# A change to a kernel

A Trainium2 kernel in raw Bass. Each change is traced through the code before it is run; then its result is given, and at the end why.

## The inputs

From the reference program:

~~~python
D_MODEL = 2048
BATCH = 1
SEQ = 256
DEPTH = 1
N_MEM = 256
D_MIX = D_MODEL
GROUP_W = D_MIX // 4
GLA_HEADS = 4
GLA_DV = GROUP_W // GLA_HEADS
GLA_DK = GLA_DV // 2
GLA_QK = GLA_HEADS * GLA_DK
GLA_V = GLA_HEADS * GLA_DV
GLA_RANK = 16
GLA_GATE_NORM = 16.0
GLA_CHUNK = 64
FNET_GROUPS = 4
FNET_CH = GROUP_W // FNET_GROUPS
HY_W = GROUP_W
HY_ORDER = 2
HY_BANDS = 16
HY_EMB = 2 * HY_BANDS + 1
HY_FFN = 64
HY_DECAY_SLOW = -math.log(1e-2) / 1.5
HY_DECAY_FAST = -math.log(1e-2) / 0.3
SC_W = GROUP_W
SHORT_W = 3
IN_SPLITS = (GLA_QK, GLA_QK, GLA_V, GLA_V, 2 * GLA_RANK, GROUP_W, 3 * HY_W, 3 * SC_W)
D_IN = 2 * GLA_QK + 2 * GLA_V + 2 * GLA_RANK + GROUP_W + 3 * HY_W + 3 * SC_W
XA_HEADS = 4
XA_HD = D_MODEL // XA_HEADS
D_FF = ((8 * D_MODEL // 3 + 255) // 256) * 256
EPS = 1e-6
DEPTH_2 = 2
CHUNK = 64
Q_BLOCK = 128
N_A = DEPTH_2 // 2
N_B = DEPTH_2 - N_A
CONV_E = D_MODEL
CONV_WIDTH = 31
DIFF_HEADS = 8
DIFF_HEAD_DIM = 128
DIFF_V = DIFF_HEADS * 2 * DIFF_HEAD_DIM
def setup_inputs(seed=0):
    out = dict(first_inputs(seed))
    for name, value in second_inputs(seed + 1).items():
        if name != "x":
            out[name + "_2"] = value
    return out
def setup_inputs(seed=0):
    import zlib
    import numpy as np
    out = dict(_drawn_inputs(seed))
    spreads = {}
    factors = {'gla_gk_b': 4.565,
     'gla_norm_g': 8.0,
     'hy_ffn_b1': 8.0,
     'hy_ffn_b2': 7.66,
     'hy_sin_freq': 8.0,
     'grp_norm_g': 3.203,
     'mem_norm_g': 8.0,
     'a_norm_g_2': 4.831,
     'a_dw_b_2': 2.892,
     'a_ln_g_2': 6.014,
     'a_ln_b_2': 6.394,
     'kv_norm_g_2': 5.857,
     'k_norm_g_2': 8.0,
     'b_norm_g_2': 6.071,
     'b_q_norm_g_2': 8.0,
     'b_subln_g_2': 8.0}
    for name, (base, spread) in spreads.items():
        noise = np.random.default_rng([zlib.crc32(name.encode()), seed]).standard_normal(out[name].shape)
        drawn = base * np.exp(spread * noise) if base else spread * noise
        out[name] = __import__('jax').numpy.asarray(drawn.astype(out[name].dtype))
    for name, factor in factors.items():
        out[name] = (out[name] * factor).astype(out[name].dtype)
    return out
~~~

## The kernel

This version passes the check below. Parts that the changes do not touch are left out, as marked.

~~~python
import math
import numpy as np
import concourse.bass as bass
from concourse import mybir
F32 = mybir.dt.float32
F32R = mybir.dt.float32r
U32 = mybir.dt.uint32
AF = mybir.ActivationFunctionType
AL = mybir.AluOpType
AX = mybir.AxisListType
P = 128
T = 256
# ... lines 13 to 23 left out
GAINS = [
    ("norm", "norm_g", 48, 0, 0), ("mem", "mem_norm_g", 16, 0, 48), ("anorm", "a_norm_g_2", 16, 0, 64),
    ("kvn", "kv_norm_g_2", 16, 0, 80), ("bn", "b_norm_g_2", 16, 0, 96), ("lng", "a_ln_g_2", 16, 0, 112),
    ("lnb", "a_ln_b_2", 16, 1, 0), ("dwb", "a_dw_b_2", 16, 1, 16), ("gla", "gla_norm_g", 1, 1, 32),
    ("grp", "grp_norm_g", 12, 1, 33), ("kn", "k_norm_g_2", 1, 1, 45), ("qn", "b_q_norm_g_2", 1, 1, 46),
# ... lines 29 to 39 left out
    def done(self, kind, *key, by=1):
        self.count[kind] = self.count.get(kind, 0) + by
        if self.counting:
            assert not key or (kind,) + key not in self.at, (kind, key)
            self.at[(kind,) + key] = self.count[kind]
        return self.sem(kind), by
    def landed(self, kind, *key):
        return self.done(kind, *key, by=16)
    def of(self, kind, *key):
        return self.sem(kind), 1 if self.counting else self.at[(kind,) + key]
# ... lines 50 to 58 left out
class Engine:
    def __init__(self, e):
        self.e, self.seen = e, {}
    def wait_ge(self, sem, value):
        if self.seen.get(sem.name, 0) < value:
            self.seen[sem.name] = value
            self.e.wait_ge(sem, value)
# ... lines 66 to 81 left out
    def reduce(self, o, i, op, **kw):
        return self.e.tensor_reduce(o, i, AX.X, op, **kw)
# ... lines 84 to 93 left out
class Ring:
    def __init__(self, signals, banks):
        self.signals, self.banks, self.held, self.at = signals, banks, [], {}
    def take(self, key, freed_by):
        n = len(self.held)
        self.held.append(freed_by)
        self.at[key] = n % len(self.banks)
        free = self.held[n - len(self.banks)] if n >= len(self.banks) else None
        return self.ap(key), self.signals.of(*free) if free else (self.signals.sem("w_used"), 0)
# ... lines 103 to 112 left out
def build_program(nc, I, C, out):
    S = Signals(nc)
    done, landed, of, now = S.done, S.landed, S.of, S.now
# ... lines 116 to 124 left out
    TMP = at("TMP", 116, [1024])
# ... lines 126 to 170 left out
    EX, PT = TMP[:, 0:512], TMP[:, 512:1024]
# ... lines 172 to 188 left out
    MROW = TMP[0:1, 768:1024]
    banks = [nc.alloc_psum_tensor(f"ps{i}", [P, 512], F32) for i in range(8)]
    pairs = [(banks[0], banks[1]), (banks[2], banks[3])]
    pa, pb = Ring(S, banks[4:6]), Ring(S, banks[6:8])
    columns = {"free": 8}
    def cols(name, n):
        if name not in columns:
            columns[name] = ST[:, columns["free"]:columns["free"] + n]
            columns["free"] += n
            assert columns["free"] <= 256
        return columns[name]
# ... lines 200 to 203 left out
    def mixgain(k):
        return gain("gla") if k < 4 else gain("grp", k - 4)
    def diff_exps(n):
        a = GC[:, 2:4, :] if n % 2 == 0 else TMP[:, 0:512].rearrange("p (m c) -> p m c", m=2)
        return a
    def diff_turned(n):
        return GC[:, 4, :] if n % 2 == 0 else TMP[:, 512:768]
# ... lines 211 to 216 left out
    lam = cols("lam", 4)
    sg = cols("sg", 2)
    chunks, number = [], {}
    def plan(name, by, W, c0, w=512, r0=0, kt=16, order=None):
        number[name] = len(chunks)
        W = I[W]
        W = W[0] if len(W.shape) == 3 else W
        chunks.append((by, W, c0, w, r0, kt, order or list(range(0, kt, 4 if w == 512 else 16))))
    for name, by, c0, w in (("g", "act", 1024, 512), ("scb", "act", 3616, 512), ("hy0", "act", 2080, 512),
                            ("hy1", "act", 2592, 512), ("hy2", "act", 3104, 512), ("scc", "act", 4128, 512),
                            ("sch", "dve", 4640, 512), ("qk", "act", 0, 512), ("lr", "dve", 1536, 32),
# ... lines 228 to 234 stand in the diff
        plan(("xq", i), "act", "w_xq", i * 512)
    for i in range(4):
        plan(("xo", i), "act", "w_xo", i * 512)
    for a, b in ((0, 6), (6, 11)):
        for i in range(a, b):
            plan(("gate", i), "act", "w_gate_up", i * 512)
            plan(("up", i), "dve", "w_gate_up", DFF + i * 512)
        for i in range(4):
            plan(("down", a, i), "dve" if a == 0 else "act", "w_down", i * 512, r0=a * 512, kt=(b - a) * 4)
    for i in range(4):
        plan(("cb", i), "act", "a_w_in_2", D + i * 512)
        plan(("ca", i), "dve", "a_w_in_2", i * 512)
    for i in range(4):
        plan(("cz", i), "act", "a_w_in_2", 2 * D + i * 512)
    for i in range(4):
        plan(("co", i), "act", "a_w_out_2", i * 512)
    for i in range(4):
        plan(("dk", i), "dve", "w_kv_2", i * 512)
    for i in range(4):
        plan(("dv", i), "act", "w_kv_2", (4 + i) * 512)
    for i in range(4):
        plan(("dq", i), "dve", "b_w_in_2", i * 512)
    for i in range(4):
# ... lines 258 to 264 stand in the diff
            for name in names:
                _, W, c0, w, r0, kt, order = chunks[number[name]]
                per, ks = (4, 2) if w == 512 else (16, 16)
                k = order[m]
                src = W[r0 + k * P:r0 + (k + per) * P, c0:c0 + w].rearrange("(k p) c -> p k c", p=P)
                for j in range(per // ks):
                    ends[name] = len(halves) + 1
                    line.append((name, m * (per // ks) + j, (m + 1) * per == kt and (j + 1) * ks == per))
                    halves.append((len(pieces), j * ks * w, ks, w))
                pieces.append((src, per, w))
    for name in number:
        if name in TOGETHER:
            plan_pieces((name, TOGETHER[name]))
        elif name not in TOGETHER.values():
# ... lines 279 to 298 left out
    def evicted(name):
        by = chunks[number[name]][0]
        return of("evict_" + by, number[name])
    def evict(name):
        by = chunks[number[name]][0]
        return done("evict_" + by, number[name])
    def mixslice(i):
        return MIX[:, :, i * 512:(i + 1) * 512]
    def nat(buf):
        return lambda t, k: buf[:, t, k * P:(k + 1) * P]
    def heads(ap, c=128):
# ... lines 310 to 315 stand in the diff
    def put_each(name, j, steps):
        for n, step in enumerate(steps):
            if step:
                put(name, j + n, step)
    def ahead(h):
        return min(h + min(3, h // 2), len(halves) - 1)
    put("g", -1, ("x1T", 0))
    put_each("g", 0, [("x1T", k) for k in range(2, 16, 2)])
    put("g", 7, ("sine", 1))
    put_each("scb", 0, [("x1sq", 0), ("sine", 2), ("x1sq", 1), ("g_out",)])
    put_each("scb", 2, [("decay", 0), None, ("window", 0, 0), ("window", 0, 1), ("decay", 1), ("window", 1, 0)])
    put_each("scb", 5, [("filter", 0, 0), ("filter", 0, 1)])
    put_each("scb", 6, [("hf", 0, 0), ("hf", 0, 1)])
    put_each("hy0", 0, [("window", 1, 1), ("ED", 0, 1), ("spectrum", 0), ("combine", 0)])
    put("hy0", 0, ("ED", 0, 0))
    put_each("hy0", 4, [("filter", 1, 0), ("filter", 1, 1)])
    put_each("hy0", 5, [("hf", 1, 0), ("hf", 1, 1), ("ED", 1, 1)])
    put("hy0", 6, ("ED", 1, 0))
    put_each("hy1", 0, [("spectrum", 1), ("combine", 1)])
    put("hy1", 3, ("tables",))
    for n, i in (("hy1", 0), ("hy2", 1), ("scc", 2), ("qk", 3)):
        put_each(n, 3, [("short", i, s) for s in range(3)])
    put("scc", 0, ("fold", 0, 0))
    put("scc", 2, ("fold", 0, 1))
    put_each("scc", 6, [("back", 0, 0), ("back", 0, 1)])
    put("sch", 2, ("fold", 1, 0))
    put("sch", 4, ("fold", 1, 1))
    put("sch", 7, ("back", 1, 0))
    put_each("qk", 0, [("back", 1, 1), ("norm", 2), ("rdiag",), ("rows",)])
# ... lines 345 to 370 stand in the diff
    for h in range(4):
        n = ("xq", h + 1) if h < 3 else ("xo", 0)
        put(n, 0, ("qxT", h))
        for s, j in (("att", 1), ("attT", 3 if h < 3 else 2), (("atto", 0), 5 if h < 3 else 3), (("atto", 1), 6 if h < 3 else 4)):
            put(n, j, (s, h) if isinstance(s, str) else (s[0], h, s[1]))
    for i in range(4):
        n = ("xo", i + 1) if i < 3 else ("gate", 0)
        put_each(n, 0, [("x3T", 4 * i), ("x3T", 4 * i + 2)])
    for i in range(11):
        put(("down", 0, 0) if i == 5 else ("down", 6, 0) if i == 10 else ("gate", i + 1), 0, ("ffT", i))
    for i in range(4):
        n = ("down", 6, i + 1) if i < 3 else ("cb", 0)
        put_each(n, 0, [("x4T", 4 * i), ("x4T", 4 * i + 2)])
    put_each(("cb", 0), 2, [("x4scale", 0), ("x4scale", 1), ("x4sq", 0), ("x4sq", 1), ("x4r",)])
    conv_slots = [(n, i) for i in range(4) for n in ("cb", "ca")] + [("cz", i) for i in range(4)]
    conv_slots = [(n, j) for n in conv_slots for j in range(8)]
    START, PACE = 18, 9.1
    def conv_put(slot, *steps):
        put(*conv_slots[int(slot)], *steps)
# ... lines 390 to 397 left out
        conv_put(pair_end(q), ("centre", q) if q > 1 else ("copy", q))
        if q < 6:
            conv_put(max(pair_end(q) + 1, 16 * ((q + 2) // 2) + 18), ("tap0", q + 2))
    conv_put(pair_end(1) + 1, ("provisional",))
    conv_put(pair_end(1) + 2, ("centre", 0), ("centre", 1))
    conv_put(pair_end(1) + 4, ("square", 0), ("square", 1), ("add", 1))
    for q in range(2, 7):
        conv_put(pair_end(q) + 1, ("square", q))
        conv_put(pair_end(q) + 2, ("add", q))
    for i in range(3):
        conv_put(8 * i + 73, ("zT", i))
# ... lines 409 to 415 stand in the diff
    out_put(94, ("normal", 1), ("gate_z", 0), ("y_hi", 0), ("y_lo", 0))
    out_put(95, ("silu_y", 1), ("gate_z", 1), ("y_hi", 1), ("y_lo", 1))
    out_put(97, ("zT", 3))
    for q in range(2, 8):
        out_put(92 + 2 * q, ("normal", q), ("silu_y", q))
        out_put(93 + 2 * q, ("gate_z", q), ("y_hi", q), ("y_lo", q))
    put_each(("co", 1), 6, [("x5T", 0), ("x5T", 2)])
    for i in range(1, 4):
        n = ("co", i + 1) if i < 3 else ("dk", 0)
        put_each(n, 0, [("x5T", 4 * i), ("x5T", 4 * i + 2)])
    put_each(("dk", 0), 2, [("x5bT", k) for k in range(0, 12, 2)])
    put_each(("dk", 1), 0, [("x5bT", 12), ("x5bT", 14)])
    for i in range(4):
        put(("dk", i + 1) if i < 3 else ("dv", 0), 3, ("dkT", i))
    diff_slots = [(("dq", i), j) for i in range(4) for j in range(8)] + [(("dz", i), j) for i in range(4) for j in range(8)]
    diff_slots += [(("do", 0), j) for j in range(8)]
    def diff_put(slot, *steps):
        put(*diff_slots[slot], *steps)
# ... lines 434 to 437 left out
        for lag, what in ((7, "dscale"), (6, "dsquare"), (5, "do"), (4, "dcopy"), (3, "dt"), (2, "dp"), (1, "dexp"), (0, "ds")):
# ... lines 439 to 445 left out
    def pe_program(engine):
        e = Engine(engine)
        def turn(key, freed_by, src):
            b, free = pa.take(key, freed_by)
# ... lines 450 to 454 left out
        def turn_nat(stage, k, buf):
            turn((stage, k), ("T_lo", stage, k), lambda t, j: buf[:, t, (k + j) * P:(k + j + 1) * P])
# ... lines 457 to 459 left out
        def filters(o, t):
            e.wait_ge(*of("sine", 2))
            e.wait_ge(*of("d_hw3", 0))
            for half in range(2):
                b, free = pa.take(("filter", o, t, half), ("filter", o, t, half))
# ... lines 465 to 468 left out
        def spectrum(o):
            e.wait_ge(*of("ED", o, 1))
            e.wait_ge(*of("d_fd", 2))
            for part, ring, kind in ((0, pa, "pa"), (1, pb, "pb")):
                for t in range(2):
                    b, free = ring.take(("spectrum", o, part, t), ("spectrum", o, part))
# ... lines 475 to 477 left out
        def fold(o, a):
            ring, kind = (pa, "pa") if a == 0 else (pb, "pb")
            e.wait_ge(*(of("short", 0, 2) if o == 0 else of("back", 0, 1)))
            for j in (a, 2 + a):
                b, free = ring.take(("fold", o, j), ("fold", o, a))
# ... lines 483 to 486 left out
        def back(o, t):
            b, free = pb.take(("back", o, t), ("back", o, t))
# ... lines 489 to 495 left out
        def gates(d):
            b, free = pa.take(("gates", d), ("gate_min", d))
# ... lines 498 to 502 left out
            i.then_inc(*done("pa", ("gates", d)))
        def scores(d):
            e.wait_ge(*of("decayed", d, "ks"))
            for par in range(2):
                b, free = pa.take(("scores", d, par), ("score", d, par))
# ... lines 508 to 515 left out
                i.then_inc(*done("pa", ("scores", d, par)))
        def states(d):
            order = (0, 1, 2) if d == 0 else (3, 2, 1)
            e.wait_ge(*of("kn", d))
            e.wait_ge(*evicted("v"))
            for par in range(2):
                b, free = pb.take(("states", d, par), ("state", d))
                e.wait_ge(*free)
                for h in range(4):
                    for n, c in enumerate(order):
# ... lines 526 to 530 left out
                i.then_inc(*done("pb", ("states", d, par)))
        def gla_out(s):
            b, free = pb.take(("glao", s), ("gla_scaled", s))
            e.wait_ge(*free)
            e.wait_ge(*of("state", 1))
            e.wait_ge(*of("score", 1, 1))
            groups = [[], []]
            for h in range(4):
                for c in (2 * s, 2 * s + 1):
                    half = slice((c % 2) * 64, (c % 2) * 64 + 64)
                    hp = slice((h % 2) * 64, (h % 2) * 64 + 64)
                    o = b[half, h * 128:(h + 1) * 128]
                    n = (h % 2) * T + ((h // 2) * 2 + c // 2) * 64
                    src = slice((h // 2) * T + c * 64, (h // 2) * T + c * 64 + 64)
                    v = VV[half, c // 2, h * 128:(h + 1) * 128]
                    groups[c % 2] += [(c % 2, o, SCORE[0][half, n:n + 64], v), (c % 2, o, SCORE[1][half, n:n + 64], v)]
                    if c > 0:
                        groups[h % 2].append((c % 2, o, QE[0][hp, src], STATE[0][hp, h // 2, c - 1, :]))
                    if c < 3:
                        groups[h % 2].append((c % 2, o, QE[1][hp, src], STATE[1][hp, h // 2, 2 - c, :]))
            begun = set()
            for c, o, l, r in groups[0]:
                i = e.matmul(o, l, r, c not in begun, False)
                begun.add(c)
            i.then_inc(*done("gla_group", s))
            e.wait_ge(*of("gla_group", s))
            for c, o, l, r in groups[1]:
                i = e.matmul(o, l, r, c not in begun, False)
# ... lines 559 to 568 stand in the diff
            for s in range(2):
                i = e.matmul(b[:, :], FU[:, s, g * 128:(g + 1) * 128], FC[:, s, :], s == 0, s == 1)
# ... lines 571 to 576 stand in the diff
                e.matmul(o, buf[:, s * P:(s + 1) * P], CC[:, 0, :], True, False)
                i = e.matmul(o, buf[:, T + s * P:T + (s + 1) * P], CC[:, 1, :], False, True)
            i.then_inc(*done("pb", ("fy", g)))
        def attend(h):
            b, free = pa.take(("att", h), ("att_exp", h))
            e.wait_ge(*free)
            e.wait_ge(*of("qxT", 4 * h + 2))
            e.wait_ge(*of("xkT", 14))
            for t in range(2):
                for j in range(4):
                    i = e.matmul(b[:, t * T:(t + 1) * T], QX[:, 4 * h + j, t * P:(t + 1) * P], XK[:, 4 * h + j, :], j == 0, j == 3)
            i.then_inc(*done("pa", ("att", h)))
        def attend_out(h, q):
            k = 4 * h + 2 * q
            b, free = pb.take(("atto", k), ("T_lo", "xo", k))
# ... lines 592 to 605 left out
        def stats_part():
            b, free = pa.take(("stats_part",), ("stats_part", 0))
# ... lines 608 to 610 left out
        def stats():
            b, free = pa.take(("stats",), ("variance", 2))
# ... lines 613 to 616 left out
        def stats_spread():
            b, free = pb.take(("statsT",), ("normalised", 7))
# ... lines 619 to 624 left out
            pb.take(("y",), ("T_lo", "y", 10))
        def diff_scores(n):
            h, t = n // 2, n % 2
            nk = P * (t + 1)
            b, free = pa.take(("ds", n), ("diff_exp", n))
# ... lines 630 to 639 left out
        def diff_turn(n):
            t = n % 2
            b, free = pa.take(("dt", n), ("diff_T", n))
# ... lines 643 to 647 left out
        def diff_out(n):
            h, t = n // 2, n % 2
            b, free = pb.take(("do", n), ("diff_o", n))
# ... lines 651 to 656 left out
        def step(what, *a):
            k = a[0] if a else None
            if what == "sine":
                b, free = pa.take(("sine", k), ("sine", k))
# ... lines 661 to 668 left out
            elif what == "spread":
                b, free = pa.take(("spread",), ("lambda", "all"))
# ... lines 671 to 673 left out
                e.matmul(b[:, 0:1], ONE[0:1, :], lam[0:1, 3:4], True, True).then_inc(*done("pa", ("spread",)))
# ... lines 675 to 686 left out
            elif what == "rows":
                b, free = pa.take(("rows",), ("rows", 0))
# ... lines 689 to 693 left out
            elif what == "gates":
                gates(k)
            elif what == "kn":
                e.wait_ge(*of("decayed", k, "kd"))
                turn(("kn", k), ("kn", k), lambda p_, s: KD[k][:, p_ * T + s * P:p_ * T + (s + 1) * P])
            elif what == "scores":
                scores(k)
            elif what == "states":
                states(k)
            elif what == "glao":
                gla_out(k)
            elif what == "fnet1":
                fnet1(k)
            elif what == "fnet2":
                fnet2(k)
            elif what == "mixT":
                e.wait_ge(*(of("gla_o", 1) if k < 4 else of("normed", k // 4)))
                turn_nat("mix", k, MIX)
# ... lines 712 to 722 left out
            elif what == "attT":
                e.wait_ge(*of("att_p", k))
                turn(("attT", k), ("att_T", k), lambda t, mt: EX[:, t * T + mt * P:t * T + (mt + 1) * P])
# ... lines 726 to 730 left out
            elif what == "ffT":
                e.wait_ge(*evicted(("up", k)))
                for q in (0, 2):
                    turn(("ff", 4 * k + q), ("T_lo", "ff", 4 * k + q), lambda t, j: AC[:, t, (q + j) * P:(q + j + 1) * P])
# ... lines 735 to 740 left out
            elif what == "tap0":
                pb.take(("taps", k), ("copied", k) if k < 2 else ("centred", k))
            elif what == "provisional":
                b, free = pa.take(("provisional",), ("provisional", 0))
# ... lines 745 to 773 left out
        def first_half(xhi, xlo, hi, lo, ps):
# ... lines 775 to 779 left out
            e.wait_ge(*of("T_lo", "x1", 0))
# ... lines 781 to 786 left out
        def operand(name):
            kind = name if isinstance(name, str) else name[0]
            if kind in ("xkv",):
                return (Bhi, Blo), "mem"
            if kind == "mo":
                return (Ahi, Alo), "mix"
# ... lines 793 to 802 left out
            if kind == "co":
# ... lines 804 to 814 left out
        for h, (name, part, _) in enumerate(line):
            c = number[name]
            _, _, _, w, r0, kt, order = chunks[c]
            (xhi, xlo), stage = operand(name)
            ps = psum(name)
            seq = [k + j for k in order for j in range(4 if w == 512 else 16)]
# ... lines 821 to 823 left out
            if part == 0:
                for s in behind.get((name, -1), ()):
                    step(*s)
            if h == 0:
                first_half(xhi, xlo, hi, lo, ps)
            else:
# ... lines 830 to 832 left out
                for j in range(ks):
                    kk = seq[k + j]
                    e.wait_ge(*of("T_lo", stage, (r0 // P if stage == "ff" else 0) + kk // 2 * 2))
# ... lines 836 to 841 left out
                    early = stage == "mix" and kk in (8, 9)
# ... lines 843 to 849 left out
            for s in behind.get((name, part), ()):
                step(*s)
    GAIN = {"x1": lambda k: gain("norm", k), "mix": mixgain, "mem": lambda k: gain("mem", k),
            "x2": lambda k: gain("norm", 16 + k), "x3": lambda k: gain("norm", 32 + k), "x4": lambda k: FA[:, k:k + 1],
            "x5": lambda k: gain("kvn", k), "x5b": lambda k: gain("bn", k), "o": lambda k: sg[:, k % 2:k % 2 + 1]}
    SPLIT = {"x1": (Ahi, Alo), "mix": (Ahi, Alo), "mem": (Bhi, Blo), "x2": (Ahi, Alo), "x3": (Ahi, Alo), "x4": (Ahi, Alo),
             "x5": (Ahi, Alo), "x5b": (Dhi, Dlo), "o": (Ohi, Olo), "xo": (Bhi, Blo), "ff": (Fhi, Flo)}
    LAID = {"x1": XT, "mem": MEMT}
    def split_slot(stage, k):
        if (stage, k) == ("mix", 8):
            return 0
        return k if stage != "ff" or k < 24 else k - 24
    def act_program(engine):
        e = Engine(engine)
        def t_hi(stage, k, ring, kind, key):
            b, n = flat(LAID[stage][:, k:k + 2, :]) if stage in LAID else ring.ap(key), split_slot(stage, k)
            hi = EHI if (stage, k) == ("mix", 8) else SPLIT[stage][0]
# ... lines 867 to 878 left out
        def evict_squares(name, stage, i):
            ps, ss, c = psum(name), cols(("add", stage), 8), slice(i * 512, (i + 1) * 512)
            e.wait_ge(*of("x_add", stage, i, 0))
            e.activation(ps[0], X[:, 0, c], AF.Square, accum_out=ss[:, i:i + 1])
            e.wait_ge(*of("x_add", stage, i, 1))
            e.activation(ps[1], X[:, 1, c], AF.Square, accum_out=ss[:, 4 + i:5 + i]).then_inc(*evict(name))
# ... lines 885 to 891 left out
        def evict_chunk(name):
            kind, i = (name, 0) if isinstance(name, str) else (name[0], name[-1])
            r1, r2, r3 = (cols(("r", s), 2) for s in ("x1", "x2", "x3"))
            rm, ra, rd = (cols(("r", s), 2) for s in ("mem", "x4b", "x5"))
# ... lines 896 to 903 left out
            elif kind == "qk":
                e.wait_ge(*of("normed", 3))
# ... lines 906 to 908 left out
            elif kind == "fnet":
                evict_copy(name, lambda h: FU[:, h, :], scale=r1)
            elif kind == "mo":
                evict_squares(name, "x2", i)
            elif kind == "xkv" and i < 4:
                e.wait_ge(*of("rstd", "mem"))
# ... lines 915 to 917 left out
            elif kind == "xkv":
                e.wait_ge(*of("T_lo", "mem", 14))
# ... lines 920 to 941 left out
            elif kind == "co":
                evict_squares(name, "x5", i)
            elif kind == "dk":
                evict_head_squares(name, i, of("pa", ("dkT", 4 * i - 2)) if i else full(("co", 3)))
# ... lines 946 to 952 left out
        def gate_logs(d):
            b = pa.ap(("gates", d))
            e.wait_ge(*of("pa", ("gates", d)))
# ... lines 956 to 988 left out
        def silu_y(q):
# ... lines 990 to 992 left out
            elif q:
                e.wait_ge(*of("T_lo", "y", 2 * (q - 1 if q < 3 else q - 3)))
# ... lines 995 to 1001 left out
        def step(what, *a):
# ... lines 1003 to 1006 left out
            elif what == "g_out":
                e.wait_ge(*of("T_lo", "x1", 14))
                e.wait_ge(*of("rstd", "x1"))
                evict_copy("g", lambda h: MIX[:, h, 0:512], AF.Silu, cols(("r", "x1"), 2))
            elif what == "x1sq":
# ... lines 1012 to 1014 left out
                e.activation(JUNK[:, :], X[:, k, :], AF.Square, accum_out=cols(("ss", "x1"), 2)[:, k:k + 1]) \
# ... lines 1016 to 1026 left out
            elif what == "window":
# ... lines 1028 to 1032 left out
                elif t:
                    e.wait_ge(*of("T_lo", "x1", 14))
                e.activation(WIN[t][:, :], DEC[:, :], AF.Exp, scale=ALT[:, t, 64:65]).then_inc(*done("window", k, t))
            elif what == "spectrum":
                if k:
                    e.wait_ge(*of("spectrum", 0, 1))
                for part, ring, kind in ((0, pa, "pa"), (1, pb, "pb")):
                    e.wait_ge(*of(kind, ("spectrum", k, part)))
                    e.activation(ODD[:, part, :], ring.ap(("spectrum", k, part, 1))[:, :]).then_inc(*done("odd", k, part))
            elif what == "norm":
                ss = cols(("ss", "group", k), 2)
                if k == 2:
                    e.wait_ge(*of("back", 1, 1))
                elif k == 3:
                    e.wait_ge(*of("short", 3, 3))
# ... lines 1048 to 1054 stand in the diff
            elif what == "qkT":
                e.wait_ge(*of("pa", ("qkT", k)))
                e.activation((QT, KT)[k][:, :, :], kc(pa.ap(("qkT", k))[:, :]), scale=0.125 if k == 0 else 1.0) \
                    .then_inc(*done("qkT", k))
            elif what == "rows":
                e.wait_ge(*of("pa", ("rows",)))
                e.activation(RROW[:, :], pa.ap(("rows",))[:, 0:T]).then_inc(*done("rows", 0))
            elif what == "gln":
# ... lines 1063 to 1070 stand in the diff
                e.wait_ge(*of("pb", ("fy", 3)))
                for s in range(2):
                    e.activation(MIX[:, s, 512:1024], pb.ap(("fy", s))[:, :]).then_inc(*done("fnet", s))
            elif what == "mixT":
                if k != 8:
                    e.wait_ge(*full("fnet"))
                e.wait_ge(*of("d_g1", 0))
                t_hi("mix", k, pa, "pa", ("mix", k))
            elif what == "memsq":
                e.wait_ge(*of("d_m", 1))
                for t in range(2):
                    e.activation(XM[:, t, :], MEM[:, t, :], AF.Square, accum_out=cols(("ss", "mem"), 2)[:, t:t + 1]) \
                        .then_inc(*done("mem_sq", t))
            elif what == "memT":
                t_hi("mem", k, pa, "pa", ("mem", k))
            elif what == "x2T":
                e.wait_ge(*full(("mo", 3)))
                t_hi("x2", k, pa, "pa", ("x2", k))
# ... lines 1089 to 1095 stand in the diff
                i.then_inc(*done("att_exp", k))
            elif what == "atto":
                n = 4 * k + 2 * a[1]
                e.wait_ge(*full(("xkv", 7)))
                t_hi("xo", n, pb, "pb", ("atto", n))
            elif what == "x3T":
                e.wait_ge(*full(("xq", 3)))
                t_hi("x3", k, pa, "pa", ("x3", k))
            elif what == "ffT":
                e.wait_ge(*full(("xo", 3) if k < 6 else ("down", 0, 3)))
                for q in (0, 2):
# ... lines 1107 to 1111 left out
            elif what == "x4sq":
                e.wait_ge(*of("x4_scaled", k))
                e.activation(XF[:, k, :], X[:, k, :], AF.Square, accum_out=cols(("ss", "x4b"), 2)[:, k:k + 1]) \
# ... lines 1115 to 1150 left out
            elif what == "x5bT":
                e.wait_ge(*full(("co", 3)))
# ... lines 1153 to 1180 left out
        for h, (name, part, last) in enumerate(line):
            if part == 0:
                for s in behind.get((name, -1), ()):
                    step(*s)
# ... lines 1185 to 1190 left out
            for s in behind.get((name, part), ()):
                step(*s)
            if last:
                evict_chunk(name)
    def dve_program(engine):
        e = Engine(engine)
        def t_lo(stage, k, ring, key):
            b, n = flat(LAID[stage][:, k:k + 2, :]) if stage in LAID else ring.ap(key), split_slot(stage, k)
            hi, lo = (EHI, ELO) if (stage, k) == ("mix", 8) else SPLIT[stage]
# ... lines 1200 to 1205 left out
            i.then_inc(*done("T_lo", stage, k))
        def add_x(name, stage, i):
# ... lines 1208 to 1211 left out
            if i == 3:
                e.wait_ge(*evicted(name))
                e.reduce(cols(("ss", stage), 2), kc(cols(("add", stage), 8), 4), AL.add).then_inc(*done("x_ss", stage))
        def head_norm(name):
            ps, rd = psum(name), cols(("r", "x5"), 2)
            ss, r = cols(("head_ss", name[1] % 2), 8), cols(("head_r", name[1] % 2), 8)
            for h in range(2):
                e.wait_ge(*of("head_sq", name, h))
                e.reduce(ss[:, 4 * h:4 * h + 4], heads(ND[:, h, :]), AL.add).then_inc(*done("head_sum", name, h))
            e.wait_ge(*of("rstd", name))
            for h in range(2):
                rb = r[:, 4 * h:4 * h + 4].unsqueeze(2).to_broadcast([P, 4, 128])
                i = e.stt(heads(ND[:, h, :]), heads(ps[h]), rd[:, h:h + 1], rb, AL.mult, AL.mult)
# ... lines 1225 to 1229 left out
        def evict_chunk(name):
# ... lines 1231 to 1242 left out
            elif kind == "lr":
                e.wait_ge(*of("normed", 3))
# ... lines 1245 to 1247 left out
            elif kind == "mo":
# ... lines 1249 to 1280 left out
            elif kind == "co":
# ... lines 1282 to 1320 left out
        def filter_sums(o, t):
# ... lines 1322 to 1326 left out
            if t == 0:
                e.wait_ge(*now("ED_step"))
                e.wait_ge(*of("d_sk", o))
                e.tensor_tensor(ED[0:1, 0, 0:512], ED[0:1, 0, 0:512], TMP[0:1, 0:512], AL.add)
# ... lines 1331 to 1360 left out
        def fold(o, a):
# ... lines 1362 to 1373 left out
            e.tensor_tensor(TMP[:, 0:512], bi[:, :], im, AL.mult)
            e.tensor_tensor(yi, br[:, :], im, AL.mult)
            e.tensor_tensor(TMP[:, 512:1024], bi[:, :], re, AL.mult).then_inc(*done("fold", o, a))
            e.wait_ge(*of("fold", o, a))
            e.tensor_tensor(yr, yr, TMP[:, 0:512], AL.subtract)
            e.tensor_tensor(yi, yi, TMP[:, 512:1024], AL.add).then_inc(*done("product", o, a))
# ... lines 1380 to 1383 left out
        def gate_minima(d):
            b = pa.ap(("gates", d))
# ... lines 1386 to 1407 left out
        def decay_args(d):
            ref, end = (32, 63) if d == 0 else (31, 0)
            B = ch(BB[:, :])
            def spread(j):
                return B[:, :, j:j + 1].to_broadcast([P, 8, 64])
            e.wait_ge(*of("cumsum", d))
            e.tensor_tensor(ch(QS[d][:, :]), B, spread(ref), AL.subtract).then_inc(*done("decay_arg", d, "qs"))
            e.tensor_tensor(ch(KD[d][:, :]), spread(end), B, AL.subtract).then_inc(*done("decay_arg", d, "kd"))
# ... lines 1416 to 1420 left out
        def scores(d):
# ... lines 1422 to 1424 left out
            for par in range(2):
                e.wait_ge(*of("pa", ("scores", d, par)))
                e.copy_predicated(ch(SCORE[d][:, par * T:(par + 1) * T]), mask, ch(pa.ap(("scores", d, par))[:, 0:T])) \
                    .then_inc(*done("score", d, par))
        def states(d):
            order = (0, 1, 2) if d == 0 else (3, 2, 1)
            for par in range(2):
                e.wait_ge(*of("pb", ("states", d, par)))
            e.wait_ge(*of("decay_exp", d, "dk"))
            for p_ in range(2):
                for i, c in enumerate(order):
                    u = pb.ap(("states", d, c % 2))[:, p_ * T + (i // 2) * P:p_ * T + (i // 2 + 1) * P]
                    kind = ("state", d) if p_ and i == 2 else ("state_step",)
                    if i == 0:
                        e.tensor_copy(STATE[d][:, p_, 0, :], u).then_inc(*done(*kind))
                    else:
# ... lines 1441 to 1450 stand in the diff
            e.wait_ge(*of("gla_scaled", s))
            e.wait_ge(*evicted("g"))
            e.tensor_tensor(MIX[:, s, 0:512], MIX[:, s, 0:512], sq, AL.mult).then_inc(*done("gla_o", s))
        def taps(q, piece):
            b = pb.ap(("taps", q))
            e.wait_ge(*of("tap0", q))
            for j in range(max(4 * piece, 1), min(4 * piece + 4, CW)):
                for k in (2 * q, 2 * q + 1):
                    o = b[:, k % 2 * T:(k % 2 + 1) * T]
                    if j > 1:
# ... lines 1461 to 1470 left out
        def stats():
            b, dm, sq, var, part = pa.ap(("stats",)), cols("dm", 2), cols("dm_sq", 2), cols("var", 2), cols("part", 4)
# ... lines 1473 to 1477 left out
            e.tensor_tensor(sq, dm, dm, AL.mult).then_inc(*done("mean_sq", 0))
            e.wait_ge(*of("mean_sq", 0))
            e.wait_ge(*of("variance", 1))
            e.tensor_tensor(var, var, sq, AL.subtract).then_inc(*done("variance", 2))
# ... lines 1482 to 1498 left out
        def y_lo(q):
            s = slice(2 * q, 2 * q + 2)
            e.wait_ge(*of("T_hi", "y", 2 * q))
            e.tensor_tensor(Clo[:, s, :], kc(y_bank(q)[:, :]), f(Chi[:, s, :]), AL.subtract).then_inc(*done("T_lo", "y", 2 * q))
# ... lines 1503 to 1513 left out
        def step(what, *a):
# ... lines 1515 to 1519 left out
            elif what == "lambda":
# ... lines 1521 to 1523 left out
                e.reduce(lam[0:1, 0:2], LP[0:1, 0:4:2, :], AL.add).then_inc(*done("lambda", "sums"))
# ... lines 1525 to 1528 left out
            elif what == "spread":
                e.wait_ge(*of("pa", ("spread",)))
                e.tensor_scalar(LAM[:, 0:1], pa.ap(("spread",))[:, 0:1], -1.0, AL.mult).then_inc(*done("lambda", "all"))
# ... lines 1532 to 1543 left out
            elif what == "normed":
# ... lines 1545 to 1547 left out
                e.tensor_scalar(o[:, 1, :], o[:, 1, :], r[:, 1:2], AL.mult).then_inc(*done("normed", k))
            elif what == "rdiag":
                r = cols(("r", "x1"), 2)
                e.wait_ge(*of("pb", ("back", 1, 1)))
                e.wait_ge(*of("rstd", "x1"))
                e.wait_ge(*of("d_id", 0))
                e.tensor_scalar(RDIAG[:, 0, :], IDN[:, :], r[:, 0:1], AL.mult)
                e.tensor_scalar(RDIAG[:, 1, :], IDN[:, :], r[:, 1:2], AL.mult).then_inc(*done("rows_diag", 0))
            elif what == "gmin":
                gate_minima(k)
            elif what == "gcum":
                gate_sums(k)
            elif what == "dargs":
# ... lines 1561 to 1576 stand in the diff
            elif what == "mixT":
                e.wait_ge(*of("d_g1", 0))
                t_lo("mix", k, pa, ("mix", k))
            elif what == "memT":
                t_lo("mem", k, pa, ("mem", k))
            elif what == "x2T":
                t_lo("x2", k, pa, ("x2", k))
            elif what in ("xkT", "qxT"):
                e.wait_ge(*of("mem_sq", 1))
                for q in (4 * k, 4 * k + 2):
                    e.wait_ge(*of("pa", (what, q)))
                    e.tensor_copy((XK if what == "xkT" else QX)[:, q:q + 2, :], kc(pa.ap((what, q))[:, :])).then_inc(*done(what, q))
            elif what == "att":
                b, mx, sm = pa.ap(("att", k)), cols(("att_max", k), 2), cols(("att_sum", k), 2)
                e.wait_ge(*of("pa", ("att", k)))
                e.reduce(mx, kc(b[:, :]), AL.max).then_inc(*done("att_step"))
# ... lines 1593 to 1599 left out
            elif what == "attT":
                if k:
                    e.wait_ge(*of("pb", ("atto", 4 * k - 2)))
                e.wait_ge(*of("pa", ("attT", k)))
                e.tensor_copy(PT, pa.ap(("attT", k))[:, :]).then_inc(*done("att_T", k))
# ... lines 1605 to 1640 left out
            elif what in ("dkT", "dqT"):
                dst, g, scale = (DKT, "kn", 1.0) if what == "dkT" else (DQT, "qn", 128 ** -0.5)
                e.wait_ge(*full(("co", 3) if what == "dkT" else ("dv", 3)))
# ... lines 1644 to 1647 left out
            elif what == "dexp":
                nk = P * (k % 2 + 1)
                e.wait_ge(*of("pa", ("ds", k)))
                e.reduce(cols(("dmax", k % 4), 2), pa.ap(("ds", k))[:, 0:2 * nk].rearrange("p (m c) -> p m c", m=2), AL.max, negate=True) \
# ... lines 1652 to 1669 left out
        for h, (name, part, last) in enumerate(line):
            if part == 0:
                for s in behind.get((name, -1), ()):
                    step(*s)
# ... lines 1674 to 1678 left out
            for s in behind.get((name, part), ()):
                step(*s)
            if last:
                evict_chunk(name)
    def pool_program(engine):
        e = Engine(engine)
        def rstd(name, ss, n, width, r):
            e.wait_ge(*of("half", 0))
            e.tensor_scalar(r, ss, 1.0 / width, AL.mult, EPS, AL.add).then_inc(*done("mean_square"))
# ... lines 1688 to 1700 left out
        def add_rstd(stage):
            e.wait_ge(*of("x_ss", stage))
            rstd(stage, cols(("ss", stage), 2), 2, D, cols(("r", stage), 2))
        def evict_chunk(name):
# ... lines 1705 to 1712 left out
            elif kind == "qk":
                e.wait_ge(*of("normed", 3))
# ... lines 1715 to 1719 left out
            elif kind == "mo" and i == 3:
# ... lines 1721 to 1727 left out
            elif kind == "co" and i == 3:
                add_rstd("x5")
            elif kind in ("dk", "dq"):
                if name == ("dk", 0):
                    e.wait_ge(*full(("co", 3)))
# ... lines 1733 to 1746 left out
        def step(what, *a):
            k = a[0] if a else None
            if what == "x1sq" and k == 1:
                e.wait_ge(*of("x1_sq", 1))
                rstd("x1", cols(("ss", "x1"), 2), 2, D, cols(("r", "x1"), 2))
            elif what == "window" and a == (0, 1):
                e.wait_ge(*of("window", 0, 1))
                e.dma_start(DEC[:, :], I["hy_decay"].flatten()[1024:2048].partition_broadcast(P)).then_inc(*landed("d_dec", 1))
            elif what == "ED" and a == (0, 0):
                e.wait_ge(*of("ED", 0, 0))
                e.dma_start(TMP[0:1, 0:512], I["hy_skip"][0, 1:2, :]).then_inc(*landed("d_sk", 1))
            elif what == "gmin":
                e.wait_ge(*evicted("lr"))
                e.memset(SCORE[k][:, :], 0.0).then_inc(*done("score_zero", k))
            elif what == "tables":
                e.wait_ge(*of("spectrum", 1, 1))
                for n, (o, c) in enumerate(((IDF, "idf"), (FC, "fc"), (CC, "cc"))):
                    e.dma_start(o[:, :, :], C[c]).then_inc(*landed("d_t", n))
# ... lines 1765 to 1775 stand in the diff
                for q in range(4):
                    e.dma_start(MEMT[:, 4 * q:4 * q + 4, :], C["memT"][:, 4 * q:4 * q + 4, :]).then_inc(*landed(f"d_memT{q}", 0))
            elif what == "memsq":
                e.wait_ge(*of("mem_sq", 1))
                rstd("mem", cols(("ss", "mem"), 2), 2, D, cols(("r", "mem"), 2))
            elif what == "x4sq" and k == 1:
                e.wait_ge(*of("x4_sq", 1))
                rstd("x4b", cols(("ss", "x4b"), 2), 2, D, cols(("r", "x4b"), 2))
            elif what == "centre" and k < 2:
                centre(k)
            elif what == "add":
# ... lines 1787 to 1814 left out
        e.dma_start(TMP[0:1, 0:512], I["hy_skip"][0, 0:1, :]).then_inc(*landed("d_sk", 0))
# ... lines 1816 to 1822 left out
        for h, (name, part, last) in enumerate(line):
            if part == 0:
                for s in behind.get((name, -1), ()):
                    step(*s)
# ... lines 1827 to 1831 left out
            for s in behind.get((name, part), ()):
                step(*s)
# ... lines 1834 to 1911 left out
_INS = ["x", "mem", "norm_g", "w_in", "gla_gk_w", "gla_gk_b", "gla_norm_g", "hy_conv_w", "hy_ffn_w1", "hy_ffn_b1",
        "hy_ffn_w2", "hy_ffn_b2", "hy_ffn_w3", "hy_sin_freq", "hy_decay", "hy_skip", "sc_conv_w", "grp_norm_g",
        "w_out", "mem_norm_g", "w_xq", "w_xkv", "w_xo", "w_gate_up", "w_down", "final_norm_g", "a_norm_g_2",
# ... lines 1915 to 1917 left out
def laid_out(inputs):
# ... lines 1919 to 1927 left out
    out = {"xT": turned(inputs["x"]), "memT": turned(inputs["mem"]), "gains": gains.transpose(2, 0, 1)}
# ... lines 1929 to 1949 left out
~~~

## The check

Each version is built for the chip and then run in the instruction-level simulator with its race detector on. The run must end, and the outputs must be finite and agree with the reference within bounds. A version can fail by a data race, a semaphore race, a deadlock, NaN or inf, wrong values, a read of memory that it has not written, or a refusal by the build. The simulator fills memory that was never written with NaN and refuses most reads of bytes that still belong to an earlier tile.

## Change 1, to the kernel above

~~~diff
--- before.py
+++ after.py
@@ -228,7 +228,7 @@
                             ("v", "act", 512, 512), ("fnet", "act", 1568, 512)):
         plan(name, by, "w_in", c0, w)
     for i in range(4):
-        plan(("mo", i), "act", "w_out", i * 512, order=[8, 12, 0, 4])
+        plan(("mo", i), "act", "w_out", i * 512, order=[8, 12, 4, 0])
     for i in range(8):
         plan(("xkv", i), "act", "w_xkv", i * 512)
     for i in range(4):
@@ -258,7 +258,7 @@
         plan(("dz", i), "act", "b_w_in_2", (4 + i) * 512)
     for i in range(4):
         plan(("do", i), "dve", "b_w_out_2", i * 512)
-    TOGETHER = {("co", 0): ("co", 1)}
+    TOGETHER = {("mo", 0): ("mo", 1), ("co", 0): ("co", 1)}
     pieces, halves, line, ends = [], [], [], {}
     def plan_pieces(names):
         for m in range(len(chunks[number[names[0]]][6])):
@@ -310,6 +310,8 @@
         return ap.rearrange("p (h c) -> p h c", c=c)
     def ch(ap):
         return ap.rearrange("p (n c) -> p n c", c=64)
+    def in_turn(a, b):
+        return [(n, j) for j0 in range(0, 8, 2) for n in (a, b) for j in (j0, j0 + 1)]
     behind = {}
     def put(name, j, *steps):
         behind.setdefault((name, j), []).extend(steps)
@@ -345,26 +347,27 @@
     put("qk", 2, ("normed", 2))
     put_each("qk", 6, [("norm", 3), ("normed", 3)])
     put("lr", 0, ("qkT", 0), ("qkT", 1))
-    gla_slots = [("v", j) for j in range(8)] + [("fnet", j) for j in range(8)]
-    for n, step in ((0, ("gates", 0)), (2, ("gmin", 0)), (1, ("gln", 0)), (3, ("gcum", 0)), (4, ("dargs", 0)), (4, ("gates", 1)),
-                    (5, ("dexpo", 0)), (7, ("gmin", 1)), (6, ("dmul", 0, 0)), (6, ("gln", 1)), (7, ("dmul", 0, 1)),
-                    (8, ("scores", 0)), (8, ("gcum", 1)), (9, ("dargs", 1)), (9, ("kn", 0)), (10, ("dexpo", 1)),
-                    (10, ("states", 0)), (11, ("dmul", 1, 0)), (12, ("dmul", 1, 1)), (13, ("scores", 1)), (13, ("kn", 1)),
-                    (13, ("mixT", 8)), (14, ("states", 1)), (15, ("glao", 0))):
-        put(*gla_slots[n], step)
+    gla_slots = [("v", j) for j in range(8)] + [("fnet", j) for j in range(8)] + in_turn(("mo", 0), ("mo", 1))
+    for n, *steps in ((0, ("gates", 0)), (1, ("gln", 0)), (2, ("gmin", 0)), (3, ("gcum", 0)), (4, ("dargs", 0), ("gates", 1)),
+                      (5, ("dexpo", 0)), (6, ("dmul", 0, 0), ("gln", 1)), (7, ("dmul", 0, 1), ("gmin", 1)),
+                      (8, ("scores", 0), ("gcum", 1)), (9, ("masked", 0), ("dargs", 1), ("kn", 0)),
+                      (10, ("keys", 0), ("dexpo", 1)), (11, ("dmul", 1, 0), ("states", 0)),
+                      (12, ("decayed_states", 0), ("dmul", 1, 1), ("scores", 1)), (13, ("masked", 1), ("kn", 1), ("mixT", 8)),
+                      (14, ("keys", 1)), (15, ("states", 1)),
+                      (16, ("decayed_states", 1), ("fnet1", 0), ("fnet1", 1)),
+                      (17, ("fnet_copy", 0), ("fnet_copy", 1), ("fnet2", 0), ("fnet2", 1), ("mixT", 12)),
+                      (18, ("mixT", 14), ("fnet1", 2), ("fnet1", 3)),
+                      (19, ("fnet_copy", 2), ("fnet_copy", 3), ("fnet2", 2), ("fnet2", 3)),
+                      (20, ("fnet3",), ("norm", 1), ("glao", 0)), (21, ("glao", 1), ("gla_sq", 0)),
+                      (22, ("normed", 1), ("gla_sq", 1), ("gla_sum", 0), ("mixT", 4)), (23, ("gla_sum", 1), ("mixT", 6)),
+                      (24, ("gla_scale", 0)), (25, ("gla_scale", 1)), (26, ("mixT", 0)), (27, ("mixT", 2)), (28, ("mem",))):
+        put(*gla_slots[n], *steps)
     put(("mo", 0), -1, ("mixT", 10))
-    put(("mo", 0), 0, ("mixT", 12), ("glao", 1), ("fnet1", 0), ("fnet1", 1))
-    put(("mo", 0), 1, ("fnet2", 0), ("mixT", 14), ("fnet1", 2), ("fnet2", 1), ("fnet1", 3))
-    put(("mo", 0), 2, ("mixT", 0), ("fnet2", 2), ("fnet2", 3), ("fnet3",))
-    put(("mo", 0), 3, ("mixT", 2), ("norm", 1))
-    put(("mo", 0), 4, ("normed", 1), ("mixT", 4))
-    put(("mo", 0), 5, ("mixT", 6))
-    put(("mo", 0), 6, ("mem",))
-    put(("mo", 1), 1, ("memsq",))
-    put(("mo", 1), 5, ("lambda",))
-    put(("mo", 2), 4, ("spread",))
-    put_each(("mo", 1), 2, [("memT", k) for k in range(0, 12, 2)])
-    put_each(("mo", 2), 0, [("memT", 12), ("memT", 14)])
+    put(("mo", 2), 1, ("memsq",))
+    put_each(("mo", 2), 2, [("memT", k) for k in range(0, 12, 2)])
+    put_each(("mo", 3), 0, [("memT", 12), ("memT", 14)])
+    put(("mo", 3), 2, ("lambda",))
+    put(("mo", 3), 6, ("spread",))
     put_each(("xkv", 0), 0, [("x2T", k) for k in range(0, 16, 2)])
     for i in range(4):
         put(("xkv", i + 1), 0, ("xkT", i))
@@ -409,7 +412,7 @@
     conv_put(88, ("stats_part",))
     conv_put(91, ("square", 7), ("stats",))
     conv_put(92, ("statsT",))
-    out_slots = conv_slots + [(("co", i), j) for j0 in range(0, 8, 2) for i in range(2) for j in (j0, j0 + 1)]
+    out_slots = conv_slots + in_turn(("co", 0), ("co", 1))
     def out_put(slot, *steps):
         put(*out_slots[slot], *steps)
     out_put(93, ("normal", 0), ("silu_y", 0))
@@ -559,10 +562,6 @@
                 begun.add(c)
             i.then_inc(*done("pb", ("glao", s)))
         def fnet1(g):
-            if g == 0:
-                for s in range(2):
-                    fb, free = pb.take(("fy", s), ("fnet", s))
-                    e.wait_ge(*free)
             b, free = pa.take(("fnet1", g), ("fnet1", g))
             e.wait_ge(*free)
             e.wait_ge(*evicted("fnet"))
@@ -571,6 +570,10 @@
             i.then_inc(*done("pa", ("fnet1", g)))
         def fnet2(g):
             buf = MIX[:, g % 2, 512:1024]
+            if g == 0:
+                for s in range(2):
+                    fb, free = pb.take(("fy", s), ("fnet", s))
+                    e.wait_ge(*free)
             e.wait_ge(*of("fnet1", g))
             for s in range(2):
                 o = pb.ap(("fy", s))[:, g * 128:(g + 1) * 128]
@@ -1048,7 +1051,7 @@
                     e.wait_ge(*of("group_sq", 2))
                 else:
                     e.wait_ge(*of("fnet", 1))
-                    e.wait_ge(*of("gla_sq", 1))
+                    e.wait_ge(*of("group_sq", 3))
                 for h in range(2):
                     i = e.activation(TMP[:, h * 512:(h + 1) * 512], mixslice(k)[:, h, :], AF.Square, accum_out=ss[:, h:h + 1])
                 i.then_inc(*done("group_sq", k))
@@ -1063,8 +1066,8 @@
                 gate_logs(k)
             elif what == "dexpo":
                 decay_exps(k)
-            elif what == "glao":
-                e.wait_ge(*of("group_sq", 3))
+            elif what == "gla_sq":
+                e.wait_ge(*of("group_sq", 1))
                 e.wait_ge(*of("pb", ("glao", k)))
                 e.activation(TMP[:, k * 512:(k + 1) * 512], pb.ap(("glao", k))[:, :], AF.Square).then_inc(*done("gla_sq", k))
             elif what == "fnet3":
@@ -1089,7 +1092,7 @@
             elif what == "att":
                 b, mx, sm = pa.ap(("att", k)), cols(("att_max", k), 2), cols(("att_sum", k), 2)
                 e.wait_ge(*of("att_max", k))
-                e.wait_ge(*(of("pa", ("attT", k - 1)) if k else of("group_sq", 1)))
+                e.wait_ge(*(of("pa", ("attT", k - 1)) if k else of("gla_o", 1)))
                 for t in range(2):
                     s = slice(t * T, (t + 1) * T)
                     i = e.activation(EX[:, s], b[:, s], AF.Exp, scale=XSC, bias=mx[:, t:t + 1], accum_out=sm[:, t:t + 1])
@@ -1441,10 +1444,11 @@
                         e.wait_ge(*now("state_step"))
                         e.stt(STATE[d][:, p_, i, :], STATE[d][:, p_, i - 1, :], DK[:, d, p_, c:c + 1], u, AL.mult, AL.add) \
                             .then_inc(*done(*kind))
-        def gla_out(s):
+        def gla_sum(s):
+            e.wait_ge(*of("gla_sq", s))
+            e.reduce(cols(("ss", "gla", s), 4), heads(TMP[:, s * 512:(s + 1) * 512]), AL.add).then_inc(*done("gla_sum", s))
+        def gla_scale(s):
             sq, b = TMP[:, s * 512:(s + 1) * 512], pb.ap(("glao", s))
-            e.wait_ge(*of("gla_sq", s))
-            e.reduce(cols(("ss", "gla", s), 4), heads(sq), AL.add).then_inc(*done("gla_sum", s))
             e.wait_ge(*of("rstd", ("gla", s)))
             rb = cols(("r", ("gla", s)), 4).unsqueeze(2).to_broadcast([P, 4, 128])
             e.tensor_tensor(heads(sq), heads(b[:, :]), rb, AL.mult).then_inc(*done("gla_scaled", s))
@@ -1561,16 +1565,18 @@
                 decay_args(k)
             elif what == "dmul":
                 decayed(*a)
-            elif what == "kn":
+            elif what == "keys":
                 e.wait_ge(*of("pa", ("kn", k)))
                 e.tensor_copy(KN[k][:, :], pa.ap(("kn", k))[:, :]).then_inc(*done("kn", k))
-            elif what == "scores":
+            elif what == "masked":
                 scores(k)
-            elif what == "states":
+            elif what == "decayed_states":
                 states(k)
-            elif what == "glao":
-                gla_out(k)
-            elif what == "fnet1":
+            elif what == "gla_sum":
+                gla_sum(k)
+            elif what == "gla_scale":
+                gla_scale(k)
+            elif what == "fnet_copy":
                 e.wait_ge(*(of("normed", 3) if k < 2 else of("pb", ("fy", k - 2))))
                 e.wait_ge(*of("pa", ("fnet1", k)))
                 e.tensor_copy(MIX[:, k % 2, 512:1024], pa.ap(("fnet1", k))[:, :]).then_inc(*done("fnet1", k))
@@ -1765,11 +1771,12 @@
             elif what == "norm":
                 e.wait_ge(*of("group_sq", k))
                 rstd(("group", k), cols(("ss", "group", k), 2), 2, 512, cols(("r", ("group", k)), 2))
-            elif what == "glao":
+            elif what == "gla_sum":
                 e.wait_ge(*of("gla_sum", k))
                 rstd(("gla", k), cols(("ss", "gla", k), 4), 4, 128, cols(("r", ("gla", k)), 4))
             elif what == "mem":
                 e.wait_ge(*of("T_lo", "mix", 6))
+                e.wait_ge(*of("T_lo", "mix", 2))
                 for t in range(2):
                     e.dma_start(MEM[:, t, :], I["mem"][0, t * P:(t + 1) * P, :]).then_inc(*landed("d_m", t))
                 e.dma_start(LP[0:1, :, :], I["b_lambda_2"]).then_inc(*landed("d_lp", 0))
~~~

### Trace

1. Hunks in order.
- The `mo` chunks' `order` goes from `[8, 12, 0, 4]` to `[8, 12, 4, 0]`.
- `TOGETHER` gains `("mo", 0): ("mo", 1)`, so both PSUM pairs accumulate at once.
- `in_turn` is a new helper.
- `gla_slots` grows to 32 slots, with steps moved and renamed (`masked`, `keys`, `decayed_states`, `fnet_copy`, `gla_sq`, `gla_sum`, `gla_scale`). The mem, `memsq`, `memT`, `lambda` and `spread` steps shift later.
- `out_slots` uses `in_turn`.
- The `fy` takes on `pb` (banks 6, 7) move from `fnet1` to `fnet2`.
- `norm` 1 on ScalarE waits `group_sq` 3 instead of `gla_sq` 1.
- `gla_sq` replaces `glao` on ScalarE and waits `group_sq` 1.
- `att` 0 waits `gla_o` 1 instead of `group_sq` 1.
- `gla_out` on VectorE is split in two.
- VectorE step names change.
- On Pool, `glao` becomes `gla_sum`, and `mem` also waits `T_lo mix 2`.

2. Line order. `plan_pieces` alternates names per piece and each piece gives two halves, so the line is mo0 0,1, mo1 0,1, mo0 2,3, and so on. `in_turn` gives the same. Slots 16,17 are mo0 parts 0,1; 18,19 mo1 0,1; 20,21 mo0 2,3; 24,25 mo0 4,5; 28 is mo0 part 6. `out_slots` is unchanged in content.

3. Are the mix operands turned before TensorE asks for them? With `order=[8,12,4,0]`, mo0 part 0 needs 8,9; part 1 needs 10,11; part 2 (slot 20) 12,13; part 3 14,15; part 4 (slot 24) 4,5; part 6 (slot 28) 0,1. The turns sit at 13 (k=8), mo0 -1 (10), 17 (12), 18 (14), 22 (4), 23 (6), 26 (0), 27 (2). Steps run after their slot's matmuls, and each turn's slot is below its first use. The `T_lo` counts rise in the order 8,10,12,14,4,6,0,2, the same as the reads, so `of("T_lo", stage, ...)` is met in sequence.

4. Do mo0 and mo1 clash in the bank pairs? The numbering is lr 8, v 9, fnet 10, mo0 11, mo1 12. `psum` is left out; the same scheme already carries co0/co1 as adjacent numbers. fnet's eviction comes on ScalarE after slot 15 and waits on nothing from mo1, so mo1 can start. mo0 evicts after its part 7, before mo2 begins. Evict counts stay in the order 11, 12.

5. The `pa` ring (banks 4, 5), as takes: scores0 p0, p1, kn0, scores1 p0, p1, kn1, mix8, mix10, fnet1 0, 1, mix12, mix14, fnet1 2, 3.
- kn0 (slot 9) needs `score 0 0`, made by `masked` 0, first in VectorE's slot 9.
- scores1 p1 (12) needs `kn 0` from `keys` at 10.
- kn1 (13) needs `score 1 0` from `masked` 1 at 13; mix8 needs `score 1 1`, also there.
- mix10 needs `kn 1` from `keys` 1 at 14.
- fnet1 0 and 1 (16) need `T_lo` of 8 and 10, both earlier.
- mix12 (17) needs `fnet1 0`, first in VectorE's slot 17; mix14 needs `fnet1 1`.
- fnet1 2 and 3 need `T_lo` of 12 and 14, at 17 and 18.
Every freeing step precedes or sits in the same slot without a back edge.

6. The `pb` ring: states0 (11), states1 (15), fy 0,1 (17), glao 0 (20), glao 1 (21). states1 waits `state 0`, made at 12. fy waits `state 1`, made by `decayed_states` 1 at 16. glao s waits `("fnet", s)`, made by ScalarE's `fnet3`, first in slot 20, which waits only `pb fy 3` from TensorE's slot 19. Previously glao came before fy; the new order closes with no cycle, since fnet needs nothing from glao.

7. Does moving the `fy` takes lose a guard? `fnet1` writes `pa` only. `fnet2(0)` takes both fy banks and waits `free` before its first matmul, and g=1..3 follow on the same queue. Each `fnet2` group opens and closes (`True, False` then `False, True`) before the next opens in that bank, so clearing bits harms nobody: the Trainium skill's PSUM page says a second `first_mm` only hurts a group still open.

8. fnet copies. `fnet_copy` 0, 1 write `MIX[:, 0/1, 512:1024]`; copies 2, 3 wait `pb fy 0` and `fy 1`, so TensorE has read the old contents. `fnet3` overwrites the slice after `fy 3`. No unread bytes are lost.

9. Do TMP writers collide now? The order is `norm` 3, then `norm` 1 (waits `group_sq` 3), then `gla_sq` 0/1 (wait `group_sq` 1), `gla_sum`, `gla_scale`, then `att`. `norm` 1 drops the `gla_sq` 1 wait, but `gla_sq` now comes after it. `gla_scale` writes `sq` after `rstd(gla)`, which Pool makes only after `gla_sum`, hence after the reduce read it; VectorE had met `gla_sq` s by then. `MIX *= sq` waits `gla_scaled`. EX is written at `att` 0 after `of("gla_o", 1)`, the last read of both halves, as VectorE's `gla_o` increments come in order. PT follows `pa attT`, which follows `att`.

10. Could the glao banks be read by two engines at once? ScalarE's `gla_sq` k reads bank k; VectorE's read in `gla_scale` waits `rstd`, hence `gla_sum` and `gla_sq` k. Bank 0 with ScalarE on bank 1 is no collision under the Trainium skill's bank × quadrant rule.

11. Group 1 in MIX: `norm` 1 waits `fnet 1`. `normed` 1 on VectorE (22) follows Pool's `norm` at 20. Turn 4 waits `normed` 1, which stands before it in slot 22. Turns 0, 2 wait `gla_o` 1, made at 25.

12. Does the state chain break with its delays? `keys` 0 at 10 feeds states 0 at 11; `decayed_states` 0 at 12 uses `DK[:, 0]` while `dexpo` 1 at 10 fills d=1. STATE, KN and SCORE are indexed by d. In slot 7 `dmul 0 1` now precedes `gmin` 1; gate_minima's body is left out, but the only printed consumer of its bank, scores0 p1, still follows at slot 8.

13. Reuse by the memory load. Pool's `mem` at slot 28 waits both `T_lo mix 6` and `T_lo mix 2`. The last MIX turn is k=2, so its DMA into MEM and MEMT starts after all turns, gla and fnet work. If only the old wait stood, the load would not wait for turns 0 and 2; the added line makes it wait for them. `memsq` waits `d_m` 1, and `memT` from (mo2,2) follows. `lambda` at (mo3,2) still precedes `spread` at (mo3,6), and the `pa` ring there runs memT, spread, x2T.

14. Names: each new step name has its printed handler, and unhandled names on an engine fall through, as `gmin` already does on TensorE. New semaphore kinds: none; `gla_sq`, `gla_sum`, `gla_scaled` keep one producer each. No new operand shapes or space.

15. Weighing: ring frees, TMP hand-overs and turn order all close on printed lines. The riskiest new access is `att` 0 writing EX over the gla product, closed by `of("gla_o", 1)`; next is the MEM load, closed by the `T_lo mix 2` wait. Some residual risk lies in unseen aliasing and in `psum`. The forecast is that the version passes.

Verdict before the run: it passes the check (chance of passing: 82 in 100).

### Result

The version passed the check. It also gave the right result on a Trainium2 chip.

## Why change 1 passed

A near version deadlocked:

~~~text
DeadlockException: Deadlock detected!
simulate(): machine quiescent with 51 timeline(s) still parked — deadlock:
  core 0 I-1453: parked on SemWait { wait: SyncWait { sync_type: semaphore, id: 186, ant_name: Some("group_sq"), wait_mode: sem_ge_imm, wait_value: Some(3), wait_reg: None }, receive_overhead_ns: 35 }
  core 0 I-2206: parked on SemWait { wait: SyncWait { sync_type: semaphore, id: 107, ant_name: Some("pa"), wait_mode: sem_ge_imm, wait_value: Some(35), wait_reg: None }, receive_overhead_ns: 8 }
[cut]
~~~

From that version to this one:

~~~diff
--- before.py
+++ after.py
@@ -357,5 +357,5 @@
                       (16, ("decayed_states", 1), ("fnet1", 0), ("fnet1", 1)),
                       (17, ("fnet_copy", 0), ("fnet_copy", 1), ("fnet2", 0), ("fnet2", 1), ("mixT", 12)),
-                      (18, ("fnet1", 2), ("fnet1", 3), ("mixT", 14)),
+                      (18, ("mixT", 14), ("fnet1", 2), ("fnet1", 3)),
                       (19, ("fnet_copy", 2), ("fnet_copy", 3), ("fnet2", 2), ("fnet2", 3)),
                       (20, ("fnet3",), ("norm", 1), ("glao", 0)), (21, ("glao", 1), ("gla_sq", 0)),
~~~

One place where it breaks is slot 18. `pa` has two banks, and `take` hands its caller, to wait on, the signal of whatever frees the bank two takes earlier. With `(18, ("mixT", 14), ("fnet1", 2), ("fnet1", 3))` the takes run fnet1 0, fnet1 1, mix 12, mix 14, fnet1 2, fnet1 3. So mix 14 waits for `fnet1` 1, copied in slot 17. fnet1 2 and 3 wait for `T_lo` of mix 12 and 14, both made before slot 19.

The near version put `("fnet1", 2), ("fnet1", 3)` first. Then mix 14 needs the bank of fnet1 2, which only VectorE's `("fnet_copy", 2)` in slot 19 frees. VectorE's own slot 18 step, `t_lo("mix", k, pa, ("mix", k))`, stands ahead of that copy and needs the turn that TensorE cannot issue. That is a cycle.

The message names no step. The park on `pa` 35 is likely an engine waiting for the mix 14 turn. `group_sq` 3 is the third increment (`norm` 2, 3, then 1), due in slot 20, so its waiter, likely Pool's `norm` 1, is only downstream. The rule comes from the code: ring frees must not depend on a later step of an engine that is itself waiting for the take.

The trace in hindsight. The forecast was right. Step 5 decided it: it lists the takes as "mix12, mix14, fnet1 2, 3" and gives mix 14 the free `fnet1` 1, which is the very order that differs from the near version.

Step 4 is false in "Evict counts stay in the order 11, 12": those are chunk numbers. Nine `act` chunks precede, so at one increment each `mo` 0 and 1 raise `evict_act` to 10 and 11; the order holds.

Step 13 is false in "the `pa` ring there runs memT, spread, x2T": `LAID` holds `"mem": MEMT`, so `t_hi` and `t_lo` read MEMT for that stage and use no bank of `pa`. The printed takes there are spread and then the x2 turns, and no ring fault follows.

Step 4 also rested on the left-out `psum`, step 12 on the left-out body of `gate_minima`, and step 13 on unseen aliasing of MEM and MEMT. The pass in the simulator settles the doubts about `psum` and aliasing for that check; the right result on the chip supports it there.

To carry over. When steps of a static schedule that share a two-bank ring are moved, list the takes in issue order and check that the step freeing the bank two takes back stands, on its engine, before any step that waits for the new take.
